# A change to a kernel

A Trainium2 kernel in Tile. Each change is traced through the code before it is run; then its result is given, and at the end why.

## The inputs

From the reference program:

~~~python
D_MODEL = 1024
BATCH = 1
SEQ = 512
DEPTH = 1
N_META = 16
ATTN_HEADS = 4
ATTN_HEAD_DIM = 64
ATTN_VALUE_DIM = 2 * ATTN_HEAD_DIM
ATTN_WIDTH = ATTN_HEADS * ATTN_VALUE_DIM
CONV_WIDTH = D_MODEL - ATTN_WIDTH
CONV_K = 3
MIX_WIDTH = ATTN_WIDTH + CONV_WIDTH
IN_PROJ_WIDTH = 3 * ATTN_WIDTH + 3 * CONV_WIDTH
N_EXPERTS = 16
EC_CAPACITY_FACTOR = 2
D_FF_EXPERT = 2 * D_MODEL
ROPE_THETA = 10000.0
Q_BLOCK = 128
NORM_EPS = 1e-6
kernel_name = "hymba_diffattn_shortconv_ec_moe"
_drawn_inputs = setup_inputs
def setup_inputs(seed: int = 0) -> dict:
    key = jax.random.key(seed)
    ks = jax.random.split(key, 20)
    f32 = jnp.float32
    nrm = lambda k, shape, s: jax.random.normal(k, shape, f32) * s
    gain = lambda k, shape: 1.0 + 0.02 * jax.random.normal(k, shape, f32)
    return {
        "x": nrm(ks[0], (BATCH, SEQ, D_MODEL), 1.0),
        "meta_tokens": nrm(ks[1], (N_META, D_MODEL), 1.0),
        "mix_norm_g": gain(ks[2], (DEPTH, D_MODEL)),
        "w_in": nrm(ks[3], (DEPTH, D_MODEL, IN_PROJ_WIDTH), D_MODEL ** -0.5),
        "conv_w": nrm(ks[4], (DEPTH, CONV_K, CONV_WIDTH), CONV_K ** -0.5),
        "lambda_q1": nrm(ks[5], (DEPTH, ATTN_HEAD_DIM), 0.1),
        "lambda_k1": nrm(ks[6], (DEPTH, ATTN_HEAD_DIM), 0.1),
        "lambda_q2": nrm(ks[7], (DEPTH, ATTN_HEAD_DIM), 0.1),
        "lambda_k2": nrm(ks[8], (DEPTH, ATTN_HEAD_DIM), 0.1),
        "attn_subln_g": gain(ks[9], (DEPTH, ATTN_VALUE_DIM)),
        "w_out": nrm(ks[10], (DEPTH, MIX_WIDTH, D_MODEL), MIX_WIDTH ** -0.5),
        "ffn_norm_g": gain(ks[11], (DEPTH, D_MODEL)),
        "w_router": nrm(ks[12], (DEPTH, D_MODEL, N_EXPERTS), D_MODEL ** -0.5),
        "w_gate": nrm(ks[13], (DEPTH, N_EXPERTS, D_MODEL, D_FF_EXPERT), D_MODEL ** -0.5),
        "w_up": nrm(ks[14], (DEPTH, N_EXPERTS, D_MODEL, D_FF_EXPERT), D_MODEL ** -0.5),
        "w_down": nrm(ks[15], (DEPTH, N_EXPERTS, D_FF_EXPERT, D_MODEL), D_FF_EXPERT ** -0.5),
        "final_norm_g": gain(ks[16], (D_MODEL,)),
    }
def setup_inputs(seed=0):
    import zlib
    import numpy as np
    out = dict(_drawn_inputs(seed))
    spreads = {}
    factors = {'lambda_q1': 8.0,
     'lambda_k2': 2.9,
     'attn_subln_g': 5.13,
     'ffn_norm_g': 4.893,
     'final_norm_g': 2.848}
    for name, (base, spread) in spreads.items():
        noise = np.random.default_rng([zlib.crc32(name.encode()), seed]).standard_normal(out[name].shape)
        drawn = base * np.exp(spread * noise) if base else spread * noise
        out[name] = __import__('jax').numpy.asarray(drawn.astype(out[name].dtype))
    for name, factor in factors.items():
        out[name] = (out[name] * factor).astype(out[name].dtype)
    return out
~~~

## The kernel

This version passes the check below. Parts that the changes do not touch are left out, as marked.

~~~python
import math
from contextlib import ExitStack
import numpy as np
import concourse.bass as bass
import concourse.tile as tile
from concourse import mybir
from concourse._compat import with_exitstack
F32 = mybir.dt.float32
FR = mybir.dt.float32r
I32 = mybir.dt.int32
U32 = mybir.dt.uint32
AF = mybir.ActivationFunctionType
ALU = mybir.AluOpType
AX = mybir.AxisListType
PSUM = bass.MemoryType.PSUM
P = 128
D = 1024
DC = D // P
L = 528
NMETA = 16
HALF = L // 2
NH = 4
HD = 64
NE = 16
CAP = 66
# ... lines 26 to 28 left out
TW = 112
T0 = [0, 112, 224, 336, 416]
NT = 5
KEEP = 32
GA, GB = 224, 304
RING = (10, 3, 5)
NRAW = sum(RING)
def halves(ap):
    return ap.rearrange("p (a b) -> p a b", a=2)
def f32(ap):
    return ap.bitcast(F32)
@with_exitstack
def block_kernel(ctx: ExitStack, tc: tile.TileContext, x, meta, mix_g, w_in, conv_w, lq1, lk1, lq2,
                 lk2, sub_g, w_out, ffn_g, w_router, w_gate, w_up, w_down, fin_g, rope, out):
    nc = tc.nc
    hn2_d = nc.dram_tensor("hn2_rows", (L, D), F32, kind="Internal").ap()
    acc_d = nc.dram_tensor("acc_rows", (L, D), F32, kind="Internal").ap()
    const = ctx.enter_context(tc.tile_pool(name="const", bufs=1))
    ps = ctx.enter_context(tc.tile_pool(name="ps", bufs=1, space=PSUM))
    def psum(tag, bufs):
        return ps.tile([P, 2 * 512], F32, name=tag, tag=tag, bufs=bufs)
    def pj():
        return psum("pj", 2)
    def sc():
        return psum("sc", 1)
    def tr():
# ... lines 55 to 60 stand in the diff
    xp = early.enter_context(tc.tile_pool(name="xp", bufs=16))
    mixc = early.enter_context(tc.tile_pool(name="mixc", bufs=8))
    rot = early.enter_context(tc.tile_pool(name="rot", bufs=1))
    late = ExitStack()
    mixa = late.enter_context(tc.tile_pool(name="mixa", bufs=8, side="right"))
# ... lines 66 to 91 stand in the diff
    nc.gpsimd.iota(jp, pattern=[[1, P]], base=0, channel_multiplier=-1)
    ident = const.tile([P, P], F32, name="ident")
    nc.vector.tensor_scalar(ident, jp, 0.0, None, op0=ALU.is_equal)
    anti = const.tile([P, CAP], F32, name="anti")
    jq = const.tile([P, CAP], I32, name="jq")
    nc.gpsimd.iota(jq, pattern=[[1, CAP]], base=1 - CAP, channel_multiplier=1)
    nc.vector.tensor_scalar(anti, jq, 0.0, None, op0=ALU.is_equal)
    ones = const.tile([P, P], F32, name="ones")
    nc.vector.memset(ones, 1.0)
    eps = const.tile([P, 1], F32, name="eps")
    nc.vector.memset(eps, EPS)
    mhalf = const.tile([P, 6], F32, name="mhalf")
    nc.vector.memset(mhalf, -0.5)
    gq = const.tile([P, DC], F32, name="gq")
    nc.vector.tensor_scalar(gq, gmix, HD ** -0.5, None, op0=ALU.mult)
# ... lines 107 to 170 stand in the diff
        nc.vector.tensor_copy(rt[:TW], pr2.rearrange("p (t k) -> p t k", k=P)[:TW, 0:NT, 0])
    HS = (slice(0, HALF), slice(HALF, L))
    def split(src, shape):
        hi = whl.tile(shape, FR, name="wh", tag="wh")
        nc.scalar.copy(hi, src)
        lo = whl.tile(shape, FR, name="wl", tag="wl")
# ... lines 177 to 201 stand in the diff
            t = half().rearrange("p (c f) -> p c f", c=4)
# ... lines 203 to 257 stand in the diff
            nc.vector.scalar_tensor_tensor(vl[:TW], o, rt[:TW, t:t + 1], f32(vh[:TW]), op0=ALU.mult,
                                           op1=ALU.subtract)
            if t == NT - 1:
                nc.vector.memset(f32(vh[:KEEP]), 0.0)
# ... lines 262 to 267 stand in the diff
            nc.scalar.copy(halves(s[32 * b:32 * b + 32]), o[32 * (b ^ 1):32 * (b ^ 1) + 32])
# ... lines 269 to 275 stand in the diff
    class QCols(Cols):
        def __init__(self, h):
            super().__init__(SQ + h * P, gq)
# ... lines 279 to 305 stand in the diff
        MH[c] = pool.tile([P, L], FR, name="mx", tag="mx")
# ... lines 307 to 384 stand in the diff
            super().__init__(CX + j * P, gmix)
            self.j = j
# ... lines 387 to 393 stand in the diff
            self.j = j
        def done(self, o):
# ... lines 396 to 409 stand in the diff
            self.j = j
        def done(self, o):
# ... lines 412 to 417 stand in the diff
        r = rs.tile([P, L], F32, name="rs", tag="rs")
# ... lines 419 to 436 stand in the diff
            raw_half[0] = hraw.tile([P, 2048], F32, name="hraw", tag="hraw")
# ... lines 438 to 474 stand in the diff
    def moe_raw():
        i = moe_n[0] % NRAW
        moe_n[0] += 1
        if i < RING[0]:
            return pools[0].tile([P, 2048], F32, name="ring0", tag="ring0")
        if i < RING[0] + RING[1]:
            return hraw.tile([P, 2048], F32, name="hraw", tag="hraw")
        return pools[2].tile([P, 2048], F32, name="ring2", tag="ring2")
    tasks = []
    for e in range(NE):
        for b in range(DFF // 512):
            for w in (w_gate, w_up):
                for k in range(2):
                    tasks.append(w[0, e, k * 512:(k + 1) * 512, b * 512:(b + 1) * 512].rearrange(
                        "(c p) f -> p c f", p=P))
        for d in range(8):
            tasks.append(w_down[0, e, d * 256:(d + 1) * 256].rearrange("(c p) f -> p c f", p=P))
    queue = []
    def pump(n):
        while len(queue) < n and tasks:
            t = moe_raw()
            a = tasks.pop(0)
            nc.sync.dma_start(t.rearrange("p (c f) -> p c f", c=a.shape[1]), a)
            queue.append(t)
    rt_p = ctx.enter_context(ExitStack())
    hp = rt_p.enter_context(tc.tile_pool(name="hp", bufs=1, reuse_waits="tile"))
    h2 = hp.tile([P, NT, D], F32, name="h2")
    gbc = hp.tile([P, D], F32, name="gbc")
# ... lines 503 to 531 stand in the diff
        nc.tensor.matmul(pss[:TW, t:t + 1], ssum[:, T0[t]:T0[t] + TW], ones[:, 0:1], start=True, stop=True)
    r2 = hp.tile([P, NT], F32, name="r2")
    rsqrt(r2[:TW], pss[:TW, :NT], D)
    lgs = hp.tile([P, L], F32, name="lgs")
    nc.vector.tensor_copy(halves(lgs[:NE]), two(lg)[:NE])
    plt = tr()
    for t in range(NT):
        nc.tensor.transpose(plt[:TW, t * NE:(t + 1) * NE], lgs[:NE, T0[t]:T0[t] + TW], ident[:NE, :NE])
    lt = plt[:TW, :NT * NE].rearrange("p (t e) -> p t e", e=NE)
    af = hp.tile([P, NT, NE], F32, name="af")
    mx = hp.tile([P, NT], F32, name="mx")
    nc.vector.reduce_max(mx[:TW], lt, axis=AX.X)
    nc.vector.tensor_tensor(af[:TW], lt, mx[:TW, :, None].to_broadcast([TW, NT, NE]), op=ALU.subtract)
    nc.vector.tensor_tensor(af[:TW], af[:TW], r2[:TW, :, None].to_broadcast([TW, NT, NE]), op=ALU.mult)
    nc.scalar.activation(af[:TW], af[:TW], AF.Exp)
    ring2 = ctx.enter_context(tc.tile_pool(name="ring2", bufs=RING[2], side="right", reuse_waits="tile"))
    pools.append(ring2)
    hns = []
    for t in range(NT):
        if t % 2 == 0:
            hn2 = ring2.tile([P, 2048], F32, name="ring2", tag="ring2")
        hn = hn2[:, (t % 2) * D:(t % 2 + 1) * D]
        nc.scalar.activation(hn[:TW], h2[:TW, t], AF.Copy, scale=r2[:TW, t:t + 1])
        nc.gpsimd.tensor_tensor(hn[:TW], hn[:TW], gbc[:TW], op=ALU.mult)
        f0 = KEEP if t == NT - 1 else 0
        nc.gpsimd.dma_start(hn2_d[T0[t] + f0:T0[t] + TW], hn[f0:TW])
    pump(NRAW)
    for t in range(NT):
        f0 = KEEP if t == NT - 1 else 0
        nc.gpsimd.dma_start(acc_d[T0[t] + f0:T0[t] + TW], h2[f0:TW, t])
    nc.vector.reduce_sum(mx[:TW], af[:TW], axis=AX.X)
    nc.vector.reciprocal(mx[:TW], mx[:TW])
    nc.vector.tensor_tensor(af[:TW], af[:TW], mx[:TW, :, None].to_broadcast([TW, NT, NE]), op=ALU.mult)
# ... lines 565 to 567 left out
    for t in range(NT):
        if t < 2:
            nc.tensor.transpose(paf[0:NE, T0[t]:T0[t] + TW], af[:TW, t], ident[:TW, :TW])
        else:
            c0 = 512 + T0[t] - GA
            nc.tensor.transpose(paf[0:NE, c0:c0 + TW], af[:TW, t], ident[:TW, :TW])
    nc.vector.tensor_copy(aff[0:NE, :GA], paf[0:NE, :GA])
    nc.vector.tensor_copy(aff[32:32 + NE], paf[0:NE, 512:512 + GB])
    NR = (CAP + 7) // 8
    vals = hp.tile([P, NR * 8], F32, name="vals")
    idxu = hp.tile([P, NR * 8], U32, name="idxu")
    for k in range(NR):
        ks = slice(k * 8, k * 8 + 8)
# ... lines 581 to 584 left out
    idxf = hp.tile([P, NR * 8], F32, name="idxf")
    nc.vector.tensor_copy(idxf[:48], idxu[:48])
    nc.vector.tensor_scalar(idxf[32:48], idxf[32:48], float(GA), None, op0=ALU.add)
    pti = tr()
    nc.tensor.transpose(pti[:NR * 8, 0:48], vals[:48], ident[:48, :48])
    nc.tensor.transpose(pti[:NR * 8, 512:560], idxf[:48], ident[:48, :48])
    vi = hp.tile([P, 2, 48], F32, name="vi")
    nc.vector.tensor_copy(vi[:CAP], pti.rearrange("p (a b) -> p a b", a=2)[:CAP, :, :48])
    prv = sc()[:CAP, :2 * NE].rearrange("p (a e) -> p a e", a=2)
    nc.tensor.matmul(prv, anti[:CAP, :CAP], vi[:CAP, :, 32:48], start=True, stop=True)
    idxf2 = const.tile([P, NE], F32, name="idxf2")
    idxT = const.tile([P, NE], I32, name="idxT")
    gT = const.tile([P, NE], F32, name="gT")
    keep = hp.tile([P, NE], F32, name="keep")
    nc.vector.tensor_tensor(keep[:CAP], vi[:CAP, 0, :NE], prv[:, 0], op=ALU.is_ge)
    nc.vector.tensor_tensor(idxf2[:CAP], vi[:CAP, 1, :NE], prv[:, 1], op=ALU.subtract)
    nc.vector.tensor_tensor(idxf2[:CAP], idxf2[:CAP], keep[:CAP], op=ALU.mult)
    nc.vector.tensor_tensor(idxf2[:CAP], idxf2[:CAP], prv[:, 1], op=ALU.add)
    nc.vector.tensor_copy(idxT[:CAP], idxf2[:CAP])
    nc.vector.tensor_tensor(gT[:CAP], vi[:CAP, 0, :NE], prv[:, 0], op=ALU.max)
    rt_p.close()
    whl2 = ctx.enter_context(tc.tile_pool(name="whl2", bufs=2, reuse_waits="tile"))
    wk = ctx.enter_context(tc.tile_pool(name="wk", bufs=1, reuse_waits="tile"))
    def nextw():
        pump(NRAW)
        t = queue.pop(0)
        res = []
        for k, pool in enumerate((whl, whl2)):
            src = t[:, k * 1024:(k + 1) * 1024]
            hi = pool.tile([P, 1024], FR, name="wh", tag="wh")
            nc.scalar.copy(hi, src)
            lo = pool.tile([P, 1024], FR, name="wl", tag="wl")
            nc.vector.tensor_tensor(lo, src, f32(hi), op=ALU.subtract)
            res.append((hi, lo))
        return res
    def gather(e):
        xg = wk.tile([CAP, D], F32, name="xg", tag="xg")
        nc.gpsimd.indirect_dma_start(out=xg, out_offset=None, in_=hn2_d,
                                     in_offset=bass.IndirectOffsetOnAxis(ap=idxT[:CAP, e:e + 1], axis=0))
        return xg
    def rounded(src, shape, nm, bufs):
        hi = wk.tile(shape, FR, name=nm + "h", tag=nm + "h", bufs=bufs)
        nc.scalar.copy(hi, src)
        lo = wk.tile(shape, FR, name=nm + "l", tag=nm + "l", bufs=bufs)
        nc.vector.tensor_tensor(lo, src, f32(hi), op=ALU.subtract)
        return hi, lo
    def xT_of(xg):
        t = tr()
        for i in range(DC):
            o = (i // 4) * 512 + (i % 4) * CAP
            nc.tensor.transpose(t[:, o:o + CAP], xg[:, i * P:(i + 1) * P], ident[:CAP, :CAP])
        src = t.rearrange("p (a b) -> p a b", a=2)[:, :, :4 * CAP]
        return rounded(src, [P, 2, 4 * CAP], "xe", 1)
    def hT_of(hb):
        t = tr()
# ... lines 640 to 644 left out
    for e in range(NE):
        hT = [None] * 4
        pend = None
        for b in range(4):
            gu = pj()
            for s in range(2):
                for k in range(2):
                    w2 = nextw()
                    for ci in range(4):
                        wh, wl = w2[ci // 2]
# ... lines 655 to 673 left out
        for d in range(8):
# ... lines 675 to 677 left out
            for k in range(2):
                f = 2 * d + k
                wh, wl = w2[k]
                hh, hl = hT[f // 4]
# ... lines 682 to 695 left out
    nc.gpsimd.dma_start(gfin, bass.AP(tensor=fin_g.tensor, offset=fin_g.offset, ap=[[0, P], [1, D]]))
# ... lines 697 to 708 left out
    yh = whl.tile([CAP, D], FR, name="wh", tag="wh")
    nc.scalar.activation(yh, y[:CAP], AF.Copy, scale=g)
    yl = whl.tile([CAP, D], FR, name="wl", tag="wl")
# ... lines 712 to 722 left out
        nc.scalar.activation(o, h, AF.Square, accum_out=fs[:, 0:1])
# ... lines 724 to 733 left out
def kernel(**inputs):
# ... lines 735 to 738 left out
    for name, a in [(n, inputs[n]) for n in _INS] + [("rope", rope_tables())]:
        a = np.ascontiguousarray(a)
        arrays[f"in_{name}"] = a
        args.append(nc.dram_tensor(f"in_{name}", a.shape, mybir.dt.from_np(a.dtype), kind="ExternalInput").ap())
    args.append(nc.dram_tensor("out_0", (1, 512, D), F32, kind="ExternalOutput").ap())
# ... lines 744 to 747 left out
~~~

## The check

Each version is built for the chip and then run in the instruction-level simulator with its race detector on. The run must end, and the outputs must be finite and agree with the reference within bounds. A version can fail by a data race, a semaphore race, a deadlock, NaN or inf, wrong values, a read of memory that it has not written, or a refusal by the build. The simulator fills memory that was never written with NaN and refuses most reads of bytes that still belong to an earlier tile. Tile gives a tile its slot at its first write; tiles of one tag take their slots in the order in which the code first writes them, while other ready work may be reordered; a deadlock over slots is found when the kernel is built. The race detector takes semaphore waits and drains, with what follows from them, as order. Queue order serves between TensorE's matmuls and transposes, except in the row-tile case below; on another engine it does not order a compute instruction's write after an earlier compute instruction's read, whatever the distance. It also counts as data races, when nothing orders them, two engines on one PSUM bank and 32-partition quadrant, reads included; two matmuls from different row tiles of one tiling mode into one bank and quadrant; and two Pool instructions in which different Q7 cores both read or both write the same 16 partitions, the cores being counted from each operand's start partition. A wait on an engine's compute instruction covers its earlier compute instructions. Most reads of SBUF or PSUM bytes last written under another tensor's name are refused, padding included.

## Change 1, to the kernel above

~~~diff
--- before.py
+++ after.py
@@ -55,6 +55,8 @@
         return psum("tr", 1)
     def two(ap):
         return ap.rearrange("p (a b) -> p a b", a=2)[:, :, :HALF]
+    order = ctx.enter_context(ExitStack())
+    order.enter_context(tc.manual_schedule())
     whl = ctx.enter_context(tc.tile_pool(name="whl", bufs=2))
     hraw = ctx.enter_context(tc.tile_pool(name="hraw", bufs=RING[1]))
     early = ExitStack()
@@ -66,26 +68,25 @@
     att = ExitStack()
     vp = att.enter_context(tc.tile_pool(name="vp", bufs=1))
     ap_ = att.enter_context(tc.tile_pool(name="ap", bufs=1))
-    stk = att.enter_context(tc.tile_pool(name="stk", bufs=9))
-    pp = att.enter_context(tc.tile_pool(name="pp", bufs=2))
-    rpp = att.enter_context(tc.tile_pool(name="rpp", bufs=2))
+    rpp = att.enter_context(tc.tile_pool(name="rpp", bufs=1))
     cvp = att.enter_context(tc.tile_pool(name="cvp", bufs=1))
     smp = att.enter_context(tc.tile_pool(name="smp", bufs=3))
-    free_tags = [(pp, "p0"), (pp, "p0"), (pp, "p1"), (pp, "p1"), (cvp, "osb"), (cvp, "o2"), (cvp, "cu"),
-                 (cvp, "cy"), (cvp, "cb"), (rpp, "qsw"), (rpp, "qsw"), (rpp, "qraw")]
+    att2 = ExitStack()
+    stk = att2.enter_context(tc.tile_pool(name="stk", bufs=12))
+    pp = att2.enter_context(tc.tile_pool(name="pp", bufs=1))
     rows = [(meta, NMETA, 0), (x[0, 0:128], 128, 16), (x[0, 128:256], 128, 144), (x[0, 256:384], 128, 272),
             (x[0, 384:496], 112, 400), (x[0, 496:512], NMETA, 512)]
     xrow = [[], []]
-    for hf in range(2):
+    def load_x(hf):
         for src, n, c0 in rows:
-            pool, tag = free_tags.pop(0)
-            t = pool.tile([P, L], F32, name=tag, tag=tag)
+            t = stk.tile([P, L], F32, name="stk", tag="stk")
             nc.sync.dma_start(t[:n, :512], src[:, hf * 512:(hf + 1) * 512])
             xrow[hf].append((t, n, c0))
     def col_load(name, src, n):
         t = const.tile([P, n], F32, name=name)
         nc.scalar.dma_start(t, src.rearrange("(c p) -> p c", p=P))
         return t
+    load_x(0)
     gmix = col_load("gmix", mix_g[0], DC)
     rp = rot.tile([P, 2, L], F32, name="rp")
     jp = const.tile([P, P], I32, name="jp")
@@ -107,64 +108,72 @@
     def rsqrt(dst, ssum, n):
         nc.vector.tensor_scalar(dst, ssum, 1.0 / n, EPS, op0=ALU.mult, op1=ALU.add)
         nc.gpsimd.tensor_tensor(dst, dst, mhalf[:dst.shape[0], :dst.shape[1]], op=ALU.pow)
-    def late_consts():
-        gffn = col_load("gffn", ffn_g[0], DC)
-        gsub = col_load("gsub", sub_g[0], 1)
+    gsub = const.tile([P, 1], F32, name="gsub")
+    lam4 = const.tile([P, 4, HD], F32, name="lam4")
+    nlam = const.tile([P, 1], F32, name="nlam")
+    cw = const.tile([P, 3, NH], F32, name="cw")
+    gffn = const.tile([P, DC], F32, name="gffn")
+    wr = const.tile([P, DC, NE], F32, name="wr")
+    def const_loads():
+        nc.scalar.dma_start(gsub, sub_g[0].rearrange("(c p) -> p c", p=P))
+        for i, a in enumerate((lq1, lk1, lq2, lk2)):
+            nc.scalar.dma_start(lam4[:, i], bass.AP(tensor=a.tensor, offset=a.offset, ap=[[0, P], [1, HD]]))
+    def lam_consts():
         nc.vector.tensor_scalar(gsub, gsub, 1.0 - LAM_INIT, None, op0=ALU.mult)
-        cw = const.tile([P, 3, NH], F32, name="cw")
-        for j in range(3):
-            nc.gpsimd.dma_start(cw[:, j], conv_w[0, j].rearrange("(c p) -> p c", p=P))
-        wr = const.tile([P, DC, NE], F32, name="wr")
-        nc.gpsimd.dma_start(wr, w_router[0].rearrange("(c p) e -> p c e", p=P))
-        nc.vector.tensor_tensor(wr, wr, gffn[:, :, None].to_broadcast([P, DC, NE]), op=ALU.mult)
-        lam4 = const.tile([P, 4, HD], F32, name="lam4")
-        for i, a in enumerate((lq1, lk1, lq2, lk2)):
-            nc.gpsimd.dma_start(lam4[:, i], bass.AP(tensor=a.tensor, offset=a.offset, ap=[[0, P], [1, HD]]))
         nc.vector.tensor_tensor(lam4[:, 0::2], lam4[:, 0::2], lam4[:, 1::2], op=ALU.mult)
         lsum = const.tile([P, 2], F32, name="lsum")
         nc.vector.reduce_sum(lsum, lam4[:, 0::2], axis=AX.X)
         nc.scalar.activation(lsum, lsum, AF.Exp)
-        nlam = const.tile([P, 1], F32, name="nlam")
         nc.vector.tensor_tensor(nlam, lsum[:, 1:2], lsum[:, 0:1], op=ALU.subtract)
         nc.vector.tensor_scalar(nlam, nlam, -LAM_INIT, None, op0=ALU.add)
-        return gsub, cw, wr, nlam
+    def late_loads():
+        for j in range(3):
+            nc.sync.dma_start(cw[:, j], conv_w[0, j].rearrange("(c p) -> p c", p=P))
+        nc.sync.dma_start(gffn, ffn_g[0].rearrange("(c p) -> p c", p=P))
+        nc.sync.dma_start(wr, w_router[0].rearrange("(c p) e -> p c e", p=P))
+    def wr_gain():
+        nc.gpsimd.tensor_tensor(wr, wr, gffn[:, :, None].to_broadcast([P, DC, NE]), op=ALU.mult)
     XH, XL = [], []
-    def x_chunk(c):
-        pt = tr() if c % 2 else sc()
-        for t, n, c0 in xrow[c // 4]:
-            nc.tensor.transpose(pt[:, c0:c0 + n], t[:n, (c % 4) * P:(c % 4 + 1) * P], ident[:n, :n])
-        xh = xp.tile([P, L], FR, name="xs", tag="xs")
-        nc.scalar.copy(xh, pt[:, :L])
-        xl = xp.tile([P, L], FR, name="xs", tag="xs")
-        nc.vector.tensor_tensor(xl, pt[:, :L], f32(xh), op=ALU.subtract)
-        XH.append(xh)
-        XL.append(xl)
+    def x_turn(pts, cs):
+        for t, n, c0 in xrow[cs[0] // 4]:
+            for c in cs:
+                nc.tensor.transpose(pts[c][:, c0:c0 + n], t[:n, (c % 4) * P:(c % 4 + 1) * P], ident[:n, :n])
+    def x_split(pts, cs):
+        for c in cs:
+            xh = xp.tile([P, L], FR, name="xs", tag="xs")
+            nc.scalar.copy(xh, pts[c][:, :L])
+            xl = xp.tile([P, L], FR, name="xs", tag="xs")
+            nc.vector.tensor_tensor(xl, pts[c][:, :L], f32(xh), op=ALU.subtract)
+            XH.append(xh)
+            XL.append(xl)
     rb = rot.tile([P, L], F32, name="rb")
     rb2 = rot.tile([P, L], F32, name="rb2")
     rt = const.tile([P, NT], F32, name="rt")
-    def inv_rms():
-        ss = const.tile([P, 2, 6], F32, name="ss")
-        nc.vector.memset(ss, 0.0)
-        for hf in range(2):
-            for i, (t, n, _) in enumerate(xrow[hf]):
-                if (i + hf) % 2:
-                    junk = mixa.tile([P, 512], F32, name="mx", tag="mx")
-                    nc.vector.scalar_tensor_tensor(junk[:n], t[:n, :512], 1.0, t[:n, :512], op0=ALU.mult,
-                                                   op1=ALU.mult, accum_out=ss[:n, hf, i:i + 1])
-                else:
-                    junk = mixc.tile([P, 512], F32, name="mx", tag="mx")
-                    nc.scalar.activation(junk[:n], t[:n, :512], AF.Square, accum_out=ss[:n, hf, i:i + 1])
-        rrow = const.tile([P, 6], F32, name="rrow")
+    ss = const.tile([P, 2, 6], F32, name="ss")
+    nc.vector.memset(ss, 1.0)
+    def squares(hf):
+        for i, (t, n, _) in enumerate(xrow[hf]):
+            if i % 2:
+                junk = mixa.tile([P, 512], F32, name="mx", tag="mx")
+                nc.vector.scalar_tensor_tensor(junk[:n], t[:n, :512], 1.0, t[:n, :512], op0=ALU.mult,
+                                               op1=ALU.mult, accum_out=ss[:n, hf, i:i + 1])
+            else:
+                junk = mixc.tile([P, 512], F32, name="mx", tag="mx")
+                nc.scalar.activation(junk[:n], t[:n, :512], AF.Square, accum_out=ss[:n, hf, i:i + 1])
+    rrow = const.tile([P, 6], F32, name="rrow")
+    def inv_rms1():
         nc.vector.tensor_tensor(rrow, ss[:, 0], ss[:, 1], op=ALU.add)
         rsqrt(rrow, rrow, D)
+    def inv_rms2():
         pr = sc()
         for i, (_, n, c0) in enumerate(xrow[0]):
             nc.tensor.matmul(pr[:, c0:c0 + n], rrow[:n, i:i + 1].to_broadcast([n, P]), ident[:n, :n],
                              start=True, stop=True)
         nc.vector.tensor_copy(rb, pr[:, :L])
-        nc.gpsimd.tensor_tensor(rb2, rb, rb, op=ALU.mult)
         for a in range(2):
             nc.vector.tensor_tensor(rp[:, a], rp[:, a], rb, op=ALU.mult)
+        nc.gpsimd.tensor_tensor(rb2, rb, rb, op=ALU.mult)
+    def inv_rms3():
         pr2 = tr()
         for t in range(NT):
             nc.tensor.transpose(pr2[:TW, t * P:(t + 1) * P], rb[:, T0[t]:T0[t] + TW], ident)
@@ -177,25 +186,39 @@
         nc.vector.tensor_tensor(lo, src, f32(hi), op=ALU.subtract)
         return hi, lo
     class Cols:
+        raws = 1
         def __init__(self, c0, g):
             self.c0, self.g = c0, g
         def load(self, half):
             t = half().rearrange("p (c f) -> p c f", c=DC)
             nc.sync.dma_start(t, w_in[0, :, self.c0:self.c0 + P].rearrange("(c p) f -> p c f", p=P))
-            nc.gpsimd.tensor_tensor(t, t, self.g[:, :, None].to_broadcast([P, DC, P]), op=ALU.mult)
             self.t = t
+        def gain(self):
+            nc.gpsimd.tensor_tensor(self.t, self.t, self.g[:, :, None].to_broadcast([P, DC, P]), op=ALU.mult)
         def split(self):
             self.hl = split(self.t, [P, DC, P])
-        def mm(self):
+        def split_scaled(self):
+            hi = whl.tile([P, DC, P], FR, name="wh", tag="wh")
+            lo = whl.tile([P, DC, P], FR, name="wl", tag="wl")
+            for c in range(DC):
+                nc.scalar.activation(hi[:, c], self.t[:, c], AF.Copy, scale=self.g[:, c:c + 1])
+            for c in range(DC):
+                nc.vector.scalar_tensor_tensor(lo[:, c], self.t[:, c], self.g[:, c:c + 1], f32(hi[:, c]),
+                                               op0=ALU.mult, op1=ALU.subtract)
+            self.hl = hi, lo
+        def mm(self, part):
             hi, lo = self.hl
-            o = pj()
-            for c in range(DC):
+            if part == 0:
+                self.o = pj()
+            o = self.o
+            for c in range(4 * part, 4 * part + 4):
                 for n, (a, b) in enumerate(((lo, XH[c]), (hi, XL[c]), (hi, XH[c]))):
                     for hf in range(2):
                         nc.tensor.matmul(o[:, hf * 512:hf * 512 + HALF], a[:, c], b[:, HS[hf]],
                                          start=c == 0 and n == 0, stop=c == DC - 1 and n == 2)
-            self.done(two(o))
+            return [] if part == 0 else [self.done(two(o))]
     class Outs:
+        raws = 1
         def __init__(self, m0, c0, done):
             self.m0, self.c0, self.done = m0, c0, done
         def load(self, half):
@@ -203,55 +226,54 @@
             nc.sync.dma_start(t, w_out[0, self.m0 * P:(self.m0 + 4) * P, self.c0:self.c0 + 256].rearrange(
                 "(c p) f -> p c f", p=P))
             self.t = t
+        def gain(self):
+            pass
         def split(self):
             self.hl = split(self.t, [P, 4, 256])
-        def mm(self):
+        def mm(self, i):
             hi, lo = self.hl
-            for i in range(2):
-                o = pj()
-                for k in range(4):
-                    m = self.m0 + k
-                    for n, (a, b) in enumerate(((lo, MH[m]), (hi, ML[m]), (hi, MH[m]))):
-                        for hf in range(2):
-                            nc.tensor.matmul(o[:, hf * 512:hf * 512 + HALF], a[:, k, i * P:(i + 1) * P],
-                                             b[:, HS[hf]], start=k == 0 and n == 0, stop=k == 3 and n == 2)
-                self.done(two(o), self.c0 // P + i)
-    VW, VH, VL = [], [], []
-    class VLoad:
-        def load(self, half):
-            self.raw = []
+            o = pj()
             for k in range(4):
-                t = half().rearrange("p (c f) -> p c f", c=2)
-                nc.sync.dma_start(t, w_in[0, k * 256:(k + 1) * 256, SV:SV + 512].rearrange("(c p) f -> p c f", p=P))
-                self.raw.append(t)
-        def split(self):
-            for c in range(DC):
-                src, g = self.raw[c // 2][:, c % 2], gmix[:, c:c + 1]
-                hi = mixa.tile([P, 512], FR, name="mx", tag="mx")
-                lo = mixc.tile([P, 512], FR, name="mx", tag="mx")
-                if c % 2:
-                    nc.vector.tensor_scalar(hi, src, g, None, op0=ALU.mult)
-                else:
-                    nc.scalar.activation(hi, src, AF.Copy, scale=g)
-                nc.vector.scalar_tensor_tensor(lo, src, g, f32(hi), op0=ALU.mult, op1=ALU.subtract)
-                VW.append((hi, lo))
-        def mm(self):
-            pass
+                m = self.m0 + k
+                for n, (a, b) in enumerate(((lo, MH[m]), (hi, ML[m]), (hi, MH[m]))):
+                    for hf in range(2):
+                        nc.tensor.matmul(o[:, hf * 512:hf * 512 + HALF], a[:, k, i * P:(i + 1) * P],
+                                         b[:, HS[hf]], start=k == 0 and n == 0, stop=k == 3 and n == 2)
+            return [self.done(two(o), self.c0 // P + i)]
+    VW, VH, VL, vraw = [], [], [], []
+    def v_load(half):
+        for k in range(4):
+            t = half().rearrange("p (c f) -> p c f", c=2)
+            nc.sync.dma_start(t, w_in[0, k * 256:(k + 1) * 256, SV:SV + 512].rearrange("(c p) f -> p c f", p=P))
+            vraw.append(t)
+    def v_split(k):
+        for c in (2 * k, 2 * k + 1):
+            src, g = vraw[k][:, c % 2], gmix[:, c:c + 1]
+            hi = mixa.tile([P, 512], FR, name="mx", tag="mx")
+            lo = mixc.tile([P, 512], FR, name="mx", tag="mx")
+            if c % 2:
+                nc.vector.tensor_scalar(hi, src, g, None, op0=ALU.mult)
+            else:
+                nc.scalar.activation(hi, src, AF.Copy, scale=g)
+            nc.vector.scalar_tensor_tensor(lo, src, g, f32(hi), op0=ALU.mult, op1=ALU.subtract)
+            VW.append((hi, lo))
     class VTile:
+        raws = 0
         def __init__(self, t):
             self.t = t
-        def load(self, half):
-            pass
-        def split(self):
-            pass
-        def mm(self):
+        def mm(self, part):
             t = self.t
-            o = pj()[:TW, :512]
+            if part == 0:
+                self.o = pj()[:TW, :512]
+            o = self.o
             ts = slice(T0[t], T0[t] + TW)
-            for c in range(DC):
+            for c in range(4 * part, 4 * part + 4):
                 hi, lo = VW[c]
                 for n, (a, b) in enumerate(((XL[c], hi), (XH[c], lo), (XH[c], hi))):
                     nc.tensor.matmul(o, a[:, ts], b, start=c == 0 and n == 0, stop=c == DC - 1 and n == 2)
+            return [] if part == 0 else [self.done()]
+        def done(self):
+            t, o = self.t, self.o
             vh = vp.tile([P, 512], FR, name=f"vh{t}")
             vl = vp.tile([P, 512], FR, name=f"vl{t}")
             nc.scalar.activation(vh[:TW], o, AF.Copy, scale=rt[:TW, t:t + 1])
@@ -262,6 +284,7 @@
                 nc.vector.memset(f32(vl[:KEEP]), 0.0)
             VH.append(vh)
             VL.append(vl)
+            yield
     def rotated(o):
         s = rpp.tile([P, L], F32, name="qsw", tag="qsw")
         for b in range(4):
@@ -269,7 +292,7 @@
         q = rpp.tile([P, L], F32, name="qraw", tag="qraw")
         nc.vector.tensor_tensor(halves(q), o, halves(rp[:, 0]), op=ALU.mult)
         nc.gpsimd.tensor_tensor(s, s, rp[:, 1], op=ALU.mult)
-        nc.vector.tensor_tensor(q, q, s, op=ALU.add)
+        nc.gpsimd.tensor_tensor(q, q, s, op=ALU.add)
         return q
     LOW, UP = slice(0, 64), slice(64, 128)
     QS, KS = {}, {}
@@ -279,27 +302,30 @@
             self.h = h
         def done(self, o):
             q = rotated(o)
-            QS[self.h] = []
-            for own, oth in ((LOW, UP), (UP, LOW)):
-                t = stk.tile([P, L], FR, name="stk", tag="stk")
+            yield
+            QS[self.h] = [stk.tile([P, L], FR, name="stk", tag="stk") for _ in range(2)]
+            for t, own in zip(QS[self.h], (LOW, UP)):
                 nc.scalar.copy(t[own], q[own])
+            yield
+            for t, own, oth in zip(QS[self.h], (LOW, UP), (UP, LOW)):
                 nc.vector.tensor_tensor(t[oth], q[own], f32(t[own]), op=ALU.subtract)
-                QS[self.h].append(t)
+            yield
     class KCols(Cols):
         def __init__(self, h):
             super().__init__(SK + h * P, gmix)
             self.h = h
         def done(self, o):
             q = rotated(o)
-            KS[self.h] = []
-            for own, oth in ((LOW, UP), (UP, LOW)):
-                hh = stk.tile([P, L], FR, name="stk", tag="stk")
-                ll = stk.tile([P, L], FR, name="stk", tag="stk")
+            yield
+            KS[self.h] = [[stk.tile([P, L], FR, name="stk", tag="stk") for _ in range(2)] for _ in range(2)]
+            for (hh, _), own, oth in zip(KS[self.h], (LOW, UP), (UP, LOW)):
                 nc.scalar.copy(hh[own], q[own])
-                nc.vector.tensor_tensor(ll[own], q[own], f32(hh[own]), op=ALU.subtract)
                 nc.scalar.copy(hh[oth], q[own])
+            yield
+            for (hh, ll), own, oth in zip(KS[self.h], (LOW, UP), (UP, LOW)):
+                nc.gpsimd.tensor_tensor(ll[own], q[own], f32(hh[own]), op=ALU.subtract)
                 nc.vector.tensor_tensor(ll[oth], q[own], f32(hh[own]), op=ALU.subtract)
-                KS[self.h].append((hh, ll))
+            yield
     MH, ML = [None] * DC, [None] * DC
     def mixed(c, src):
         pool = mixa if c < NH else mixc
@@ -307,78 +333,92 @@
         nc.scalar.copy(MH[c], src)
         ML[c] = pool.tile([P, L], FR, name="mx", tag="mx")
         nc.vector.tensor_tensor(ML[c], src, f32(MH[c]), op=ALU.subtract)
-    def attend(h):
-        Q, K = QS[h], KS[h]
-        aTa = [ap_.tile([P, NT, GA], FR, name=f"aTa{i}", tag=f"aTa{i}") for i in range(2)]
-        aTb = [ap_.tile([P, NT, GB], FR, name=f"aTb{i}", tag=f"aTb{i}") for i in range(2)]
-        probs = {}
-        def scores(t):
+    class Attend:
+        def __init__(self, h):
+            self.h = h
+            self.probs = {}
+        def scores(self, t, m):
+            Q, K = QS[self.h], KS[self.h]
             qs = slice(T0[t], T0[t] + TW)
-            st = smp.tile([P, 6], F32, name="st", tag="st")
-            ex = []
-            for m in range(2):
-                s = sc()
-                for n in range(2):
-                    for hf in range(2):
-                        nc.tensor.matmul(s[:TW, hf * 512:hf * 512 + HALF], Q[m][:, qs], K[m][n][:, HS[hf]],
-                                         start=n == 0, stop=n == 1)
-                s2 = two(s)[:TW]
-                nc.vector.tensor_reduce(st[:TW, m:m + 1], s2, axis=AX.XY, op=ALU.max, negate=True)
-                e = pp.tile([P, L], F32, name=f"p{m}", tag=f"p{m}")
-                nc.scalar.activation(halves(e[:TW]), s2, AF.Exp, bias=st[:TW, m:m + 1],
-                                     accum_out=st[:TW, 2 + m:3 + m])
-                ex.append(e)
+            s = sc()
+            for n in range(2):
+                for hf in range(2):
+                    nc.tensor.matmul(s[:TW, hf * 512:hf * 512 + HALF], Q[m][:, qs], K[m][n][:, HS[hf]],
+                                     start=n == 0, stop=n == 1)
+            self.s2 = two(s)[:TW]
+        def exps(self, t, m):
+            if m == 0:
+                self.st = smp.tile([P, 6], F32, name="st", tag="st")
+                self.ex = []
+            st = self.st
+            nc.vector.tensor_reduce(st[:TW, m:m + 1], self.s2, axis=AX.XY, op=ALU.max, negate=True)
+            e = pp.tile([P, L], F32, name=f"p{m}", tag=f"p{m}", bufs=2 - m)
+            nc.scalar.activation(halves(e[:TW]), self.s2, AF.Exp, bias=st[:TW, m:m + 1],
+                                 accum_out=st[:TW, 2 + m:3 + m])
+            self.ex.append(e)
+        def combine(self, t):
+            st, ex = self.st, self.ex
             nc.vector.reciprocal(st[:TW, 4:6], st[:TW, 2:4])
             nc.vector.tensor_tensor(st[:TW, 5:6], st[:TW, 5:6], nlam[:TW], op=ALU.mult)
             nc.vector.tensor_scalar(ex[0][:TW], ex[0][:TW], st[:TW, 4:5], None, op0=ALU.mult)
             nc.vector.scalar_tensor_tensor(ex[0][:TW], ex[1][:TW], st[:TW, 5:6], ex[0][:TW],
                                            op0=ALU.mult, op1=ALU.add)
-            probs[t] = ex[0]
-        def turn(t):
-            p = probs.pop(t)
-            pt = tr().rearrange("p (k q) -> p k q", q=P)
+            self.probs[t] = ex[0]
+        def turn(self, t):
+            if t == 0:
+                self.aTa = [ap_.tile([P, NT, GA], FR, name=f"aTa{i}", tag=f"aTa{i}") for i in range(2)]
+                self.aTb = [ap_.tile([P, NT, GB], FR, name=f"aTb{i}", tag=f"aTb{i}") for i in range(2)]
+            p = self.probs.pop(t)
+            self.pt = tr().rearrange("p (k q) -> p k q", q=P)
             for k in range(NT):
-                nc.tensor.transpose(pt[:TW, k, :TW], p[:TW, T0[k]:T0[k] + TW], ident[:TW, :TW])
+                nc.tensor.transpose(self.pt[:TW, k, :TW], p[:TW, T0[k]:T0[k] + TW], ident[:TW, :TW])
+        def turned(self, t):
             f0 = KEEP if t == NT - 1 else 0
-            src = pt[:TW, :NT, f0:TW]
+            src = self.pt[:TW, :NT, f0:TW]
             if t < 2:
-                dst = [a[:TW, :, t * TW:(t + 1) * TW] for a in aTa]
+                dst = [a[:TW, :, t * TW:(t + 1) * TW] for a in self.aTa]
             else:
                 b0 = T0[t] + f0 - GA
-                dst = [a[:TW, :, b0:b0 + TW - f0] for a in aTb]
+                dst = [a[:TW, :, b0:b0 + TW - f0] for a in self.aTb]
             nc.scalar.copy(dst[0], src)
             nc.vector.tensor_tensor(dst[1], src, f32(dst[0]), op=ALU.subtract)
-        scores(0)
-        yield
-        for t in range(1, NT):
-            scores(t)
-            yield
-            turn(t - 1)
-            yield
-        turn(NT - 1)
-        yield
-        o = tr()
-        vs = slice(h * P, (h + 1) * P)
-        for (aH, aL), oo in ((aTa, o[:, 0:GA]), (aTb, o[:, 512:512 + GB])):
-            for k in range(NT):
-                for n, (a, b) in enumerate(((VL[k], aH), (VH[k], aL), (VH[k], aH))):
-                    nc.tensor.matmul(oo, a[:TW, vs], b[:TW, k], start=k == 0 and n == 0,
-                                     stop=k == NT - 1 and n == 2)
-        osb = cvp.tile([P, L], F32, name="osb", tag="osb")
-        nc.scalar.copy(osb[:, 0:GA], o[:, 0:GA])
-        nc.scalar.copy(osb[:, GA:L], o[:, 512:512 + GB])
-        o2 = cvp.tile([P, L], F32, name="o2", tag="o2")
-        nc.scalar.activation(o2, osb, AF.Square)
-        yield
-        sb = tr()
-        for hf in range(2):
-            nc.tensor.matmul(sb[:, hf * 512:hf * 512 + HALF], ones, o2[:, HS[hf]], start=True, stop=True)
-        ri = cvp.tile([P, L], F32, name="o2", tag="o2")
-        nc.scalar.activation(halves(ri), two(sb), AF.Sqrt, bias=eps, scale=1.0 / P)
-        nc.vector.reciprocal(ri, ri)
-        nc.vector.scalar_tensor_tensor(osb, osb, gsub, ri, op0=ALU.mult, op1=ALU.mult)
-        mixed(h, osb)
-        yield
+        def values(self):
+            self.o = o = tr()
+            vs = slice(self.h * P, (self.h + 1) * P)
+            for (aH, aL), oo in ((self.aTa, o[:, 0:GA]), (self.aTb, o[:, 512:512 + GB])):
+                for k in range(NT):
+                    for n, (a, b) in enumerate(((VL[k], aH), (VH[k], aL), (VH[k], aH))):
+                        nc.tensor.matmul(oo, a[:TW, vs], b[:TW, k], start=k == 0 and n == 0,
+                                         stop=k == NT - 1 and n == 2)
+        def valued(self):
+            self.osb = osb = cvp.tile([P, L], F32, name="osb", tag="osb")
+            nc.scalar.copy(osb[:, 0:GA], self.o[:, 0:GA])
+            nc.scalar.copy(osb[:, GA:L], self.o[:, 512:512 + GB])
+            self.o2 = cvp.tile([P, L], F32, name="o2", tag="o2")
+            nc.gpsimd.tensor_tensor(self.o2, osb, osb, op=ALU.mult)
+        def sums(self):
+            sb = tr()
+            for t in range(NT):
+                nc.tensor.matmul(sb[:TW, t:t + 1], self.o2[:, T0[t]:T0[t] + TW], ones[:, 0:1],
+                                 start=True, stop=True)
+            self.sb = sb[:TW, :NT]
+        def inverse(self):
+            self.ri = ri = smp.tile([P, NT], F32, name="ri", tag="ri", bufs=1)
+            rsqrt(ri[:TW], self.sb, P)
+        def spread(self):
+            self.rb = rb = tr()
+            for t in range(NT):
+                c0 = T0[t] if t < 2 else 512 + T0[t] - GA
+                nc.tensor.matmul(rb[:, c0:c0 + TW], self.ri[:TW, t:t + 1].to_broadcast([TW, P]),
+                                 ident[:TW, :TW], start=True, stop=True)
+        def normed(self):
+            osb = self.osb
+            for a, b, c in ((0, GA, 0), (GA, L, 512)):
+                nc.vector.scalar_tensor_tensor(osb[:, a:b], osb[:, a:b], gsub, self.rb[:, c:c + b - a],
+                                               op0=ALU.mult, op1=ALU.mult)
+            yield
+            mixed(self.h, osb)
+            yield
     CV = {}
     class XCols(Cols):
         def __init__(self, j):
@@ -387,7 +427,10 @@
         def done(self, o):
             u = cvp.tile([P, L + 2], F32, name="cu", tag="cu")
             nc.scalar.copy(halves(u[:, 1:L + 1]), o)
+            nc.gpsimd.memset(u[:, 0:1], 0.0)
+            nc.gpsimd.memset(u[:, L + 1:L + 2], 0.0)
             CV[self.j] = u
+            yield
     class CCols(Cols):
         def __init__(self, j):
             super().__init__(CC + j * P, gmix)
@@ -396,14 +439,14 @@
             j, u = self.j, CV[self.j]
             nc.vector.tensor_tensor(halves(u[:, 1:L + 1]), halves(u[:, 1:L + 1]), o, op=ALU.mult)
             nc.gpsimd.tensor_tensor(u[:, 1:L + 1], u[:, 1:L + 1], rb2, op=ALU.mult)
-            nc.vector.memset(u[:, 0:1], 0.0)
-            nc.vector.memset(u[:, L + 1:L + 2], 0.0)
+            yield
             y = cvp.tile([P, L], F32, name="cy", tag="cy")
             nc.scalar.activation(y, u[:, 1:L + 1], AF.Copy, scale=cw[:, 1, j:j + 1])
             for k in (0, 2):
                 nc.vector.scalar_tensor_tensor(y, u[:, k:k + L], cw[:, k, j:j + 1], y, op0=ALU.mult, op1=ALU.add)
             nc.gpsimd.tensor_tensor(y, y, rb, op=ALU.mult)
             CV[j] = y
+            yield
     class BCols(Cols):
         def __init__(self, j):
             super().__init__(CB + j * P, gmix)
@@ -412,6 +455,7 @@
             y = CV.pop(self.j)
             nc.vector.tensor_tensor(halves(y), halves(y), o, op=ALU.mult)
             mixed(NH + self.j, y)
+            yield
     SQ, SK, SV, CX, CB, CC = (i * 512 for i in range(6))
     R = [None] * DC
     def add_x(o, c):
@@ -419,18 +463,16 @@
         nc.vector.tensor_tensor(halves(r), o, halves(f32(XH[c])), op=ALU.add)
         nc.gpsimd.tensor_tensor(r, r, f32(XL[c]), op=ALU.add)
         R[c] = r
-    vload = VLoad()
-    units = [QCols(0), KCols(0), vload] + [VTile(t) for t in range(NT)] + [QCols(1), KCols(1)]
-    segs = [3, 7]
-    for h in range(2, NH):
-        units += [XCols(h - 2), CCols(h - 2), BCols(h - 2), QCols(h), KCols(h)]
-        segs.append(5)
-    for j in (2, 3):
-        units += [XCols(j), CCols(j), BCols(j)]
-    segs.append(6)
+        yield
+    units = [QCols(0), KCols(0), VTile(0), VTile(1), QCols(1), KCols(1), VTile(2), VTile(3), VTile(4),
+             QCols(2), KCols(2), XCols(0), CCols(0), BCols(0), QCols(3), KCols(3), XCols(1), CCols(1), BCols(1),
+             XCols(2), CCols(2), BCols(2), XCols(3), CCols(3), BCols(3)]
+    VSLOT = [(0, 0), (0, 1), (1, 0), (1, 1)]
+    FIRST = 4
+    n_in = len(units)
     units += [Outs(4, c, add_x) for c in range(0, D, 256)]
-    segs.append(4)
-    loaded, done_split = [0], [0]
+    last = [Outs(0, c, None) for c in range(0, D, 256)]
+    queue_of = [u for u in units if u.raws] + last
     raw_half = [None, 0]
     def half():
         if raw_half[1] % 2 == 0:
@@ -438,37 +480,115 @@
         raw_half[1] += 1
         k = (raw_half[1] - 1) % 2
         return raw_half[0][:, k * 1024:(k + 1) * 1024]
-    def ahead(i, nload, nsplit):
-        while loaded[0] < min(len(units), i + nload):
-            units[loaded[0]].load(half)
-            loaded[0] += 1
-        while done_split[0] < min(len(units), i + nsplit):
-            units[done_split[0]].split()
-            done_split[0] += 1
-    def run(i):
-        ahead(i, 4, 2)
-        units[i].mm()
-    ahead(0, 3, 1)
+    n_load, n_gain, n_split = [0], [0], [0]
+    def loads(n):
+        while n_load[0] < min(n, len(queue_of)):
+            queue_of[n_load[0]].load(half)
+            n_load[0] += 1
+    def gains(n):
+        while n_gain[0] < min(n, n_load[0]):
+            queue_of[n_gain[0]].gain()
+            n_gain[0] += 1
+    def splits(n):
+        while n_split[0] < min(n, len(queue_of)):
+            gains(n_split[0] + 1)
+            queue_of[n_split[0]].split()
+            n_split[0] += 1
+    pending = []
+    def advance():
+        for g in list(pending):
+            try:
+                next(g)
+            except StopIteration:
+                pending.remove(g)
+    load_x(1)
+    loads(2)
     nc.sync.dma_start(rp, rope.rearrange("a p l -> p a l"))
-    for c in range(DC):
-        x_chunk(c)
-    inv_rms()
-    gsub, cw, wr, nlam = late_consts()
-    u = 0
+    v_load(half)
+    const_loads()
+    late_loads()
+    pts = {0: tr(), 1: sc(), 2: pj(), 3: pj()}
+    x_turn(pts, (0, 1, 2, 3))
+    x_split(pts, (0, 1, 2, 3))
+    pts = {4: tr(), 5: sc(), 6: pj()}
+    x_turn(pts, (4, 5))
+    x_turn(pts, (6,))
+    x_split(pts, (4, 5))
+    queue_of[0].split_scaled()
+    n_gain[0] = n_split[0] = 1
+    pts[7] = tr()
+    x_turn(pts, (7,))
+    x_split(pts, (6, 7))
+    gains(2)
+    squares(0)
+    squares(1)
+    inv_rms1()
+    att_of = [Attend(h) for h in range(NH)]
+    used = [0]
+    def slot(i):
+        nonlocal rs
+        u = units[i]
+        k = i - FIRST
+        if u.raws:
+            used[0] += 1
+        nxt = used[0] + 1
+        cur = (att_of[k // NT], k % NT) if 0 <= k < NH * NT else None
+        h1, k1 = divmod(k - NT, NT)
+        old = att_of[h1] if 0 <= h1 < NH else None
+        for part in range(2):
+            if part == 1 and 1 <= k <= NH * NT:
+                att_of[(k - 1) // NT].turn((k - 1) % NT)
+            if cur:
+                cur[0].scores(cur[1], part)
+            if part == 0 and old and k1 == 1:
+                old.values()
+            if part == 0 and old and k1 == 2:
+                old.sums()
+            if part == 0 and old and k1 == 3:
+                old.spread()
+            if i == n_in and part == 0:
+                advance()
+            after = u.mm(part)
+            if cur:
+                cur[0].exps(cur[1], part)
+            if part == 0:
+                splits(nxt)
+            if part == 1 and 1 <= k <= NH * NT:
+                att_of[(k - 1) // NT].turned((k - 1) % NT)
+            if part == 0 and old and k1 == 1:
+                old.valued()
+            if part == 0 and old and k1 == 2:
+                old.inverse()
+            if part == 0 and old and k1 == 3:
+                pending.append(old.normed())
+            advance()
+            if part == 1 and cur:
+                cur[0].combine(cur[1])
+            if part == 0:
+                gains(nxt + 1)
+                loads([4, 6][i] if i < 2 else nxt + 4)
+            pending.extend(after)
+            if (i, part) in VSLOT:
+                v_split(VSLOT.index((i, part)))
+            if i == 8 and part:
+                wr_gain()
+            if i == 0 and part == 1:
+                inv_rms2()
+            if i == 1:
+                if part == 0:
+                    inv_rms3()
+                    lam_consts()
     rs = None
-    for s, n in enumerate(segs):
-        if s == len(segs) - 1:
-            att.close()
+    for i in range(len(units)):
+        if i == n_in:
+            att2.close()
             rs = late.enter_context(tc.tile_pool(name="rs", bufs=11, side="right", reuse_waits="tile"))
-        steps = None if s == 0 or s > NH else attend(s - 1)
-        taken = 0
-        for i in range(n):
-            run(u)
-            u += 1
-            while steps is not None and taken < (i + 1) * 12 / n:
-                with tc.high_priority(offset=100):
-                    next(steps, None)
-                taken += 1
+        slot(i)
+        if i == 1:
+            order.close()
+    for _ in range(3):
+        advance()
+    att.close()
     early.close()
     pools = [ctx.enter_context(tc.tile_pool(name="ring0", bufs=RING[0], reuse_waits="tile")), hraw]
     moe_n = [0]
@@ -503,29 +623,40 @@
     nc.gpsimd.dma_start(gbc, bass.AP(tensor=ffn_g.tensor, offset=ffn_g.offset, ap=[[0, P], [1, D]]))
     ssum = hp.tile([P, L], F32, name="ssum")
     lg = sc()
-    def residual(o, c):
-        hT = rs.tile([P, L], F32, name="rs", tag="rs")
-        nc.vector.tensor_tensor(halves(hT), o, halves(R[c]), op=ALU.add)
+    for i, u in enumerate(last):
+        u.done = lambda o, c: (o, c)
+    hT_c, rsd = {}, [None]
+    def res_pe(c):
+        hT = hT_c[c]
         for hf in range(2):
             nc.tensor.matmul(lg[:NE, hf * 512:hf * 512 + HALF], wr[:, c], hT[:, HS[hf]],
                              start=c == 0, stop=c == DC - 1)
         pt = tr()
         for t in range(NT):
             nc.tensor.transpose(pt[:TW, t * P:(t + 1) * P], hT[:, T0[t]:T0[t] + TW], ident)
+        nc.scalar.copy(h2[:TW, :, c * P:(c + 1) * P], pt.rearrange("p (t k) -> p t k", k=P)[:TW, :NT])
+    def res_sum(c):
+        hT = hT_c[c]
         h2sq = ssum if c == 0 else rs.tile([P, L], F32, name="rs", tag="rs")
         nc.scalar.activation(h2sq, hT, AF.Square)
         if c:
             (nc.vector if c == DC - 1 else nc.gpsimd).tensor_tensor(ssum, ssum, h2sq, op=ALU.add)
-        nc.scalar.copy(h2[:TW, :, c * P:(c + 1) * P], pt.rearrange("p (t k) -> p t k", k=P)[:TW, :NT])
-        if c == DC - 2:
-            warm = hp.tile([P, 1], F32, name="warm")
-            nc.scalar.activation(warm, hT[:, 0:1], AF.Exp, scale=0.0)
-    n0 = len(units)
-    units += [Outs(0, c, residual) for c in range(0, D, 256)]
-    for i in range(4):
-        run(n0 + i)
-        if i == 0:
+    for c in range(DC):
+        if c % 2 == 0:
+            used[0] += 1
+        (o, _), = last[c // 2].mm(c % 2)
+        if c:
+            res_pe(c - 1)
+        if c % 2 == 0:
+            splits(used[0] + 1)
+        hT = hT_c[c] = rs.tile([P, L], F32, name="rs", tag="rs")
+        nc.vector.tensor_tensor(halves(hT), o, halves(R[c]), op=ALU.add)
+        res_sum(c)
+        if c == 0:
             pump(RING[0])
+    warm = hp.tile([P, 1], F32, name="warm")
+    nc.scalar.activation(warm, hT_c[DC - 1][:, 0:1], AF.Exp, scale=0.0)
+    res_pe(DC - 1)
     late.close()
     pss = pj()
     for t in range(NT):
~~~

### Trace

1. Hunks in order.
- `order` enters `tc.manual_schedule()`; closed after `slot(1)`.
- Pools: `stk` 9→12, `rpp` 2→1, `p1` 2→1; `stk` and `pp` move to `att2`. x rows now sit in `stk`.
- Constants split into `const_loads`, `lam_consts`, `late_loads`, `wr_gain`. `x_chunk` becomes `x_turn`/`x_split` on tags tr, sc, pj. `ss` memset is 1.0.
- `Cols`: `gain`, `split_scaled`, `mm(part)`. `Outs.mm(i)`, `v_load`/`v_split`, and `VTile` in two parts.
- `rotated`: the final add moves to gpsimd. `KCols.done`: one `ll` half moves to gpsimd, `ll[own]`.
- `Attend` becomes a class; its norm uses `sums`, `inverse`, `spread`, `normed`.
- `XCols.done` gains two gpsimd memsets. The driver is `slot(i)` with the list `pending`.
- The tail uses `res_pe`/`res_sum`.

2. Space. `stk` adds 3×2112 = 6336 bytes; `pp` drops 2112 and `rpp` drops 2×2112 = 4224, a net of 0. The separate `cb` tag goes and a 20-byte `ri` comes. `rs` needs 11×2112 = 23232 bytes, against 15×2112 = 31680 released by `att2`. `stk` and `pp` lie above the `att` pools, so closing them first is the stack order. This closes.

3. Do the early PSUM slots cycle? tr, sc, pj, pj hold chunks 0 to 3. `x_split(pts, (0, 1, 2, 3))` reads all four before chunks 4, 5 and 6 rewrite tr, sc and pj. Chunk 7's tr follows `x_split(pts, (4, 5))`. Unit 0's pj follows the earlier splits. Then `pr = sc()` and `pr2 = tr()` find chunks 5 and 7 already read. There is no cycle in written order.

4. `stk`: six plus six x rows fill 12 slots. Their last readers, `squares(0)` and `squares(1)`, precede `slot(0)`; Q0's tiles come at (1,1). Heads 0 and 1 then take six each. Head 2's Q tiles come at (10,1), after head 0's last scores at i=8. Head 3's come at (15,1), after head 1's last at i=13. This closes.

5. `hraw`, three slots: Q0 and K0 fill tile 0, and v fills tiles 1 and 2. At (0,0), `splits(2)` precedes `loads(4)`, so Q1 and K1 reuse tile 0 after its readers. `loads(6)` at (1,0) reuses tile 1 after `v_split(0)` and `v_split(1)`. X0 at i=2 reuses tile 2 after (1,1). In the middle, unit number u splits through u+1 and loads item index u+4, which needs items u-2 and u-1 released. `whl`, two deep, rewrites only the previous unit's pair, whose matmuls were already emitted. The last trips follow the same formula. This closes.

6. pj: a `Cols` or `VTile` unit i's generator starts at (i+1,0), so its output is read before that slot is taken again. K0's rotation with `rpp` bufs=1 follows Q0's last step, because `pending` keeps Q0 first. X0, C0 and B0 finish at (12,0), (13,1) and (14,0), so `CV` is ready each time. The extra `advance()` at i=25 gives MH[7] before `Outs(4,...)`. `Attend` ends at i=27, with its mixed step in part 1, before `last`.

7. New norm: `sums` fills five columns and `inverse` reads PSUM on VectorE, then SBUF on Pool. `spread` writes columns 0..224 and 512..816; the overlap at T0[3]/T0[4] repeats equal values, and `start=True` overwrites. `normed` reads one PSUM tensor. For `ss` = 1.0: every used entry comes from an `accum_out`, and the ScalarE form already writes the unset `st`; for the VectorE form the Trainium skill does not say whether an earlier value is added. The finite rows that no matmul reads do not matter.

8. Tail: `rs` holds eight R, then hT0, hT1 and the c=1 square; hT2 takes R0's slot, read at c=0. Later steps release as many as they take. `(o, _), = ...` unpacks the one-item list from the replaced `done`. This closes.

9. Pool operands. Before the change, the printed Pool compute starts at partition 0. New line: `nc.gpsimd.tensor_tensor(ll[own], q[own], f32(hh[own]), op=ALU.subtract)`, with `own` UP for the second pair. Its output and both inputs then start at partition 64. Counting cores from the operand's start, core 0 takes 64–79 and core 3 takes 112–127. A full-tile Pool instruction gives 64–79 to core 4. The question is whether a wait separates the two kinds.

10. Before the UP subtraction: `q` comes from the full Pool add. ScalarE copies `hh[own]` from `q`, waiting on that add, and the UP subtraction waits on ScalarE. That orders the add and the Pool work before it. The LOW subtraction uses cores 0–3 on 0–63, sharing no partition with the UP one. This side closes for work up to the add.

11. After it, head 2. K2 is unit 10: rotation at (11,0), copies at (11,1), subtraction at (12,0). In that same `advance()` the next generator is X0's: `nc.gpsimd.memset(u[:, 0:1], 0.0)` and its twin at column L+1. Each writes 128 partitions from start 0, so cores 4–7 write 64–127, which cores 0–3 write in `ll[UP]`. The memsets touch a `cu` tile with no earlier tile in its slot, in columns that the ScalarE copy does not write. No byte that they touch makes them wait on `ll`, `q` or `hh`.

12. Head 0 repeats it. K0's `ll` is emitted at (3,0); the next Pool work is Q2's gain at (4,0), `nc.gpsimd.tensor_tensor(self.t, self.t, ...)`. Its operands are a DMA-filled `hraw` tile and `gq`, neither of which passes through K0's `ll`. It reads and writes 64–127 with cores 4–7. The later scores that wait on `ll` run on TensorE and do not hold Pool. At (12,0) another `gains` follows as well.

13. Can queue order serve? The Trainium skill's GPSIMD engine page states that consecutive Pool instructions are not a barrier between Q7 cores and that a core starts its next share while others still run. The check counts two cores both reading or both writing the same 16 partitions. The bytes differ here (`ll` against `cu`, `q` against the `hraw` tile), so byte dependencies call for no wait. If only equal bytes counted, `q`'s ordering in step 10 would close it, but two reads would be no hazard at all under that meaning. A scheduler that lifts a gain ahead of K0's add could order one pair, yet the pattern recurs over four heads and several gains.

14. Weighing. Slots, PSUM cycles, unit hand-offs and space close. The fault found is the Pool subtraction started at partition 64 beside full-tile Pool instructions with no byte dependency between, met first at K0's `ll[UP]` against Q2's gain and most plainly at X0's memsets. The forecast is a data race, with some doubt left over how narrowly the detector reads the rule.

Verdict before the run: it fails with a data race (chance of passing: 36 in 100).

### Result

The version passed the check.

## Why change 1 passed

A near version read memory that it had not written, or went out of bounds:

~~~text
RuntimeError: Attempt to read data for sbuf tensor ss_142 (id: 31) accessed memory that's partially uninitialized
~~~

From that version to this one (the hunks that bear on the fault; 11 others are left out):

~~~diff
--- before.py
+++ after.py
@@ -129,23 +129,27 @@
     def late_loads():
         for j in range(3):
-            nc.gpsimd.dma_start(cw[:, j], conv_w[0, j].rearrange("(c p) -> p c", p=P))
-        nc.gpsimd.dma_start(gffn, ffn_g[0].rearrange("(c p) -> p c", p=P))
-        nc.gpsimd.dma_start(wr, w_router[0].rearrange("(c p) e -> p c e", p=P))
+            nc.sync.dma_start(cw[:, j], conv_w[0, j].rearrange("(c p) -> p c", p=P))
+        nc.sync.dma_start(gffn, ffn_g[0].rearrange("(c p) -> p c", p=P))
+        nc.sync.dma_start(wr, w_router[0].rearrange("(c p) e -> p c e", p=P))
+    def wr_gain():
         nc.gpsimd.tensor_tensor(wr, wr, gffn[:, :, None].to_broadcast([P, DC, NE]), op=ALU.mult)
     XH, XL = [], []
-    def x_chunk(c):
-        pt = (tr, sc, pj, pj)[c % 4]()
-        for t, n, c0 in xrow[c // 4]:
-            nc.tensor.transpose(pt[:, c0:c0 + n], t[:n, (c % 4) * P:(c % 4 + 1) * P], ident[:n, :n])
-        xh = xp.tile([P, L], FR, name="xs", tag="xs")
-        nc.scalar.copy(xh, pt[:, :L])
-        xl = xp.tile([P, L], FR, name="xs", tag="xs")
-        nc.vector.tensor_tensor(xl, pt[:, :L], f32(xh), op=ALU.subtract)
-        XH.append(xh)
-        XL.append(xl)
+    def x_turn(pts, cs):
+        for t, n, c0 in xrow[cs[0] // 4]:
+            for c in cs:
+                nc.tensor.transpose(pts[c][:, c0:c0 + n], t[:n, (c % 4) * P:(c % 4 + 1) * P], ident[:n, :n])
+    def x_split(pts, cs):
+        for c in cs:
+            xh = xp.tile([P, L], FR, name="xs", tag="xs")
+            nc.scalar.copy(xh, pts[c][:, :L])
+            xl = xp.tile([P, L], FR, name="xs", tag="xs")
+            nc.vector.tensor_tensor(xl, pts[c][:, :L], f32(xh), op=ALU.subtract)
+            XH.append(xh)
+            XL.append(xl)
     rb = rot.tile([P, L], F32, name="rb")
     rb2 = rot.tile([P, L], F32, name="rb2")
     rt = const.tile([P, NT], F32, name="rt")
     ss = const.tile([P, 2, 6], F32, name="ss")
+    nc.vector.memset(ss, 1.0)
     def squares(hf):
         for i, (t, n, _) in enumerate(xrow[hf]):
~~~

The near version broke at `ss`. `squares` writes `ss[:n, hf, i:i + 1]`, with `n` equal to 16, 128, 128, 128, 112 and 16. Partitions 16 to 127 of columns 0 and 5, and 112 to 127 of column 4, are never written by it, in either half. `inv_rms1` nevertheless reads `ss[:, 0]` and `ss[:, 1]` over all 128 partitions. `nc.vector.memset(ss, 1.0)` fills those bytes first. The rule, from the check, is that an unwritten read like this one is refused even in rows no later matmul uses: `inv_rms2` takes only `rrow[:n, i:i + 1]`.

The near version allocated `ss` without a memset, and its message names `ss_142` as "partially uninitialized". The kernel before the change had `nc.vector.memset(ss, 0.0)`. With 1.0, an `accum_out` that added to the old value would shift a used sum by 1 in about 512. The bounds are not printed, so the agreement with the reference shows only that the used entries were overwritten or that such a shift stays within bounds.

The Pool subtraction on partitions 64 to 127 raised no report. Part of its ordering is visible: head 0's `scores(0, 1)` reads this `ll` on TensorE before the second half of QCols(1)'s matmuls, `mm(1)`, so QCols(1)'s ScalarE copies, and then its Pool multiply, follow that wait if the written TensorE order is kept. For gains and the `cu` memsets, the printed lines do not show which order the schedule gave.

The trace in hindsight. Steps 12 and 14 went wrong; step 13 is right that queue order does not serve and that the bytes differ. Step 12 said the scores "do not hold Pool", without following TensorE onward: the scores wait on `ll`, the second half of QCols(1)'s matmuls comes later on that engine, and its rotation waits on it. For the Q2 gain and X0's memsets, the forecast took written order as built order, although `order.close()` after `slot(1)` lets ready work move. Step 13 named this for a gain and set it aside because the pattern recurs, without asking whether the other gains and the memsets may move too. The gain needs only its DMA and `gq`, so it may precede K0's add, which later waits cover. Step 12's race must be read as not met; step 14 ranked it as found. Which order was built is not shown.

Step 7 looked at `ss` only for values and dismissed the finite unused rows. It did not say that `inv_rms1` reads them, so it missed the memset as the line that decides the near version.

To carry over. When an accumulator is filled through `[:n]` slices and then read whole, check that some line writes its remaining rows. Before calling two Pool instructions unordered, follow waits through other engines and ask whether the scheduler may move the second.
